# A change to a kernel

A Trainium2 kernel in raw Bass for eight cores. Each change is traced through the code before it is run; then its result is given, and at the end why.

## The inputs

From the reference program:

~~~python
D_MODEL = 1024
BATCH = 8
SEQ = 2048
DEPTH = 4
DEC_BATCH = 128
DEC_SEQ = 8
PAST_LEN = 16384
N_MIXERS = 3
N_A = (DEPTH + 2) // 3
N_B = (DEPTH + 1) // 3
N_C = DEPTH // 3
CONV_W = 3
CHUNK = 128
B_HEADS = 4
B_HEAD_DIM = D_MODEL // B_HEADS
POOL_WINDOWS = (2, 4, 8, 16)
POOL_GROUPS = len(POOL_WINDOWS)
POOL_GROUP_DIM = D_MODEL // POOL_GROUPS
POOL_STATE = max(POOL_WINDOWS) - 1
D_FF = 2816
EPS = 1e-6
def setup_inputs(seed: int = 0) -> dict:
    key = jax.random.key(seed)
    ks = jax.random.split(key, 24)
    nrm = lambda k, shape, s: jax.random.normal(k, shape, jnp.float32) * s
    D = D_MODEL
    return {
        "x_prompt": nrm(ks[0], (BATCH, SEQ, D), 1.0),
        "x_sample": nrm(ks[1], (DEC_BATCH, DEC_SEQ, D), 1.0),
        "state_shortconv": nrm(ks[2], (N_A, DEC_BATCH, CONV_W - 1, D), 1.0),
        "state_pool": nrm(ks[3], (N_C, DEC_BATCH, POOL_STATE, D), 1.0),
        "state_ffnconv": nrm(ks[4], (DEPTH, DEC_BATCH, CONV_W - 1, D_FF), 1.0),
        "g_mix": 1.0 + nrm(ks[5], (DEPTH, D), 0.05),
        "g_ffn": 1.0 + nrm(ks[6], (DEPTH, D), 0.05),
        "g_final": 1.0 + nrm(ks[7], (D,), 0.05),
        "a_w_in": nrm(ks[8], (N_A, D, 3 * D), D ** -0.5),
        "a_conv": nrm(ks[9], (N_A, CONV_W, D), CONV_W ** -0.5),
        "a_w_out": nrm(ks[10], (N_A, D, D), D ** -0.5),
        "b_w_in": nrm(ks[11], (N_B, D, 2 * D), D ** -0.5),
        "b_g_v": 1.0 + nrm(ks[12], (N_B, D), 0.05),
        "b_w_s": nrm(ks[13], (N_B, B_HEADS, CHUNK, CHUNK), CHUNK ** -0.5),
        "b_bias": 1.0 + nrm(ks[14], (N_B, B_HEADS, CHUNK), 0.1),
        "b_w_out": nrm(ks[15], (N_B, D, D), D ** -0.5),
        "c_w_group": nrm(ks[16], (N_C, POOL_GROUPS, POOL_GROUP_DIM, POOL_GROUP_DIM), POOL_GROUP_DIM ** -0.5),
        "c_scale": 1.0 + nrm(ks[17], (N_C, D), 0.1),
        "f_w_up": nrm(ks[18], (DEPTH, D, 2 * D_FF), D ** -0.5),
        "f_conv": nrm(ks[19], (DEPTH, CONV_W, D_FF), CONV_W ** -0.5),
        "f_conv_b": nrm(ks[20], (DEPTH, D_FF), 0.02),
        "f_w_down": nrm(ks[21], (DEPTH, D_FF, D), D_FF ** -0.5),
    }
~~~

## The kernel

This version passes the check below. Parts that the changes do not touch are left out, as marked.

~~~python
from contextlib import ExitStack
import numpy as np
import concourse.bass as bass
import concourse.mybir as mybir
from concourse.bass_utils import run_bass_kernel_spmd
F32 = mybir.dt.float32
BF16 = mybir.dt.bfloat16
ALU = mybir.AluOpType
AF = mybir.ActivationFunctionType
D = 1024
KC = 8
DFF = 2816
MC = 22
DEPTH = 4
EPS = 1e-6
SEQ = 2048
NSEQ = 16
DSEQ = 8
TP = 1024
T0 = TP + NSEQ * DSEQ
NCORES = 8
WIN = (2, 4, 8, 16)
PV_GM = 0
PV_GF = 32
PV_GFIN = 64
PV_AC = 72
PV_CS = 120
PV_FC = 128
PV_FB = 392
PV_N = 480
def _kp(w, cols):
    k = w.shape[0] // 128
    return np.ascontiguousarray(w[:, cols].reshape(k, 128, -1).transpose(1, 0, 2))
LANES = ((0, 512), (512, 512), (1024, 128))
RING = 132
NLOADSEM = 16
def load_plan():
    plan = []
    for i in range(DEPTH):
        kind = i % 3
        if kind == 0:
            plan += [("ain", i, jc, 24) for jc in range(KC)]
            plan += [("out", i, q, 16) for q in range(4)]
        elif kind == 1:
            plan += [("bv", i, h, 32) for h in range(2)]
            plan += [("bu", i, q, 16) for q in range(4)]
            plan += [("out", i, q, 16) for q in range(4)]
        else:
            plan.append(("cg", i, 0, 16))
        plan += [("up", i, m, 16) for m in range(MC)]
        plan += [("dn", i, mo, 22) for mo in range(KC)]
    return plan
def pack_stream(inp):
    parts = []
    for kind, i, x, _ in load_plan():
# ... lines 56 to 73 left out
    return np.concatenate(parts, axis=1)
class Piece:
    __slots__ = ("kind", "key", "eng", "us", "info", "after", "left", "nexts", "rank", "takes", "gives",
                 "signals", "start", "end", "ready", "load", "order", "frees", "late")
    def __init__(self, kind, key, eng, us, rank, info):
        self.kind, self.key, self.eng, self.us, self.rank, self.info = kind, key, eng, us, rank, info
        self.after, self.nexts, self.late = [], [], []
        self.takes = self.gives = self.load = None
        self.signals = ()
        self.frees, self.order = False, None
        self.start = self.end = self.ready = 0.0
class Order:
    def __init__(self):
        self.pieces = []
        self.by = {}
        self.nth = {}
        self.loads = load_plan()
        self.first_load = {(k, i, x): j for j, (k, i, x, _) in enumerate(self.loads)}
    def add(self, kind, key, eng, us, after=(), rank=5, takes=None, gives=None, signals=(), load=None, late=(), **info):
        p = Piece(kind, key, eng, us, rank, info)
        p.takes, p.gives, p.signals, p.load = takes, gives, signals, load
        p.after = [a for a in after if a is not None]
        p.late = list(late)
        self.pieces.append(p)
        self.by[(kind,) + key] = p
        return p
    def lanes(self):
        mm = (0.2158, 0.2158, 0.0558)
        self.tail = [None, None, None]
        self.kept = {}
        for pi in range(2):
            for t in range(3 if pi == 0 else 2):
                self.lane(pi, t, mm[t])
    def pe(self, kind, key, us, t, **kw):
        p = self.add(kind, key, "pe", us, rank=(1, 3, 2)[t], t=t, **kw)
        if self.tail[t] is not None:
            p.after.append(self.tail[t])
        self.tail[t] = p
        return p
    def cost(self, t, wide, narrow):
        return wide if t < 2 else narrow
    def lane(self, pi, t, mm):
        sq = []
        for c in range(KC):
            ld = self.add("xin", (pi, c, t), "sp", self.cost(t, 0.8, 0.25),
                          after=[self.by.get(("yst", pi - 1, c, t))], rank=t, signals=(f"xin{c}_{t}",), pi=pi, c=c, t=t)
            sq.append(ld)
        self.squares(pi, "m0", t, sq)
        for i in range(DEPTH):
            kind = i % 3
            name = f"m{i}"
            if kind == 0:
                h = self.norm(pi, name, t, PV_GM + i * 8, "h")
                inner = self.conv(pi, i, t, "ain", KC, h, mm)
                res = self.outs(pi, i, t, "out", inner, mm, KC)
            elif kind == 1:
                h = self.norm(pi, name, t, PV_GM + i * 8, "h")
                inner = self.spatial(pi, i, t, h, mm)
                res = self.outs(pi, i, t, "out", inner, mm, KC)
            else:
                h = self.norm(pi, name, t, PV_GM + i * 8, "pool")
                res = self.groups(pi, i, t, h, mm)
            self.squares(pi, f"f{i}", t, res)
            h = self.norm(pi, f"f{i}", t, PV_GF + i * 8, "h")
            inner = self.conv(pi, i, t, "up", MC, h, mm)
            res = self.outs(pi, i, t, "dn", inner, mm, MC)
            self.squares(pi, f"m{i + 1}", t, res)
        self.norm(pi, f"m{DEPTH}", t, PV_GFIN, "y")
    def squares(self, pi, name, t, src):
        key = (pi, name, t)
        both = self.by.get(("res", pi, 2, "cg", 7, t)) if name == "f2" else None
        last = None
        for c in range(KC):
            s = self.add("sq", key + (c,), "act", self.cost(t, 0.55, 0.23), after=[src[c]], rank=1 if c == 7 else 4,
                         takes="sq" if 0 < c < 7 else None, signals=("sq",), c=c, t=t, name=name, pi=pi,
                         src=src[c].kind, skey=src[c].key)
            if c == 0:
                last = s
            elif c < 7:
                last = self.add("acc", key + (c,), "dve", self.cost(t, 0.75, 0.35), after=[last, s, both if c == 6 else None],
                                rank=3 if c == 6 else 4, gives=s, signals=("acc",), c=c, t=t, pi=pi, name=name)
        self.add("stat", key, "pe", self.cost(t, 0.43, 0.12), after=[last, s], rank=0, takes="st",
                 signals=("grp",), t=t)
    def norm(self, pi, name, t, goff, where):
        key = (pi, name, t)
        rs = self.add("rsq", key, "act", self.cost(t, 3.9, 3.2), after=[self.by[("stat",) + key]], rank=0,
                      gives=self.by[("stat",) + key], signals=("ln", "rs"), t=t)
        out = []
        before = None
        for c in range(KC):
            if where == "pool":
                hin = self.add("phin", (pi, t, c), "act", 0.2, after=[self.by.get(("phout",) + self.before_lane(pi, t) + (c,))],
                               rank=2, takes="hf", signals=("phin",), pi=pi, t=t, c=c)
                g = c // 2
                us = self.cost(t, 2.9 if g else 2.3, 1.0 + 0.35 * (g + 1))
                p = self.add("pool", (pi, t, c), "dve", us, after=[rs, hin, before], rank=4, signals=("nrm",),
                             key3=key, pi=pi, t=t, c=c, goff=goff)
                self.add("phout", (pi, t, c), "act", 0.2, after=[p], rank=2, gives=hin, signals=("phout",), pi=pi, t=t, c=c)
            else:
                p = self.add("nrm", key + (c,), "dve", self.cost(t, 0.75, 0.35), after=[rs, before],
                             rank=4, signals=("nrm",), where=where, c=c, t=t, goff=goff, pi=pi)
                if where == "y":
                    self.add("yst", (pi, c, t), "sp", 2.0, after=[p], rank=t, signals=(f"yst{c}_{t}",), pi=pi, c=c, t=t)
            before = p
            out.append(p)
        return out
    def before_lane(self, pi, t):
        if t == 2:
            return (None, 2)
        return (pi, 0) if t == 1 else (pi - 1, 1)
    def conv(self, pi, i, t, kind, count, h, mm):
        inner = []
        for m in range(count):
# ... lines 187 to 257 left out
    def outs(self, pi, i, t, kind, inner, mm, nk):
        res = []
        cuts = ((0, 8),) if nk == KC else ((0, 8), (8, 15), (15, 22))
        for mo in range(KC):
# ... lines 262 to 269 left out
                    first = g
                g.info["first"] = first
            g.frees = kind == "dn" or mo % 2 == 1
            res.append(self.add("res", key, "dve", self.cost(t, 0.7, 0.3), after=[g], rank=1 if mo == 7 else 3, gives=first,
                                signals=("res",), t=t, mo=mo, scale=None, grp=first, last=g))
        return res
    def groups(self, pi, i, t, d, mm):
        res = []
        for c in range(KC):
            key = (pi, i, "cg", c, t)
            g = self.pe("cg", key, 2 * mm, after=[d[c | 1]], takes="O", signals=("grp",),
                        load=(pi, self.first_load["cg", i, 0]), t=t, c=c, pi=pi)
            g.frees = c == 7
            res.append(self.add("res", key, "dve", self.cost(t, 0.75, 0.35), after=[g], rank=1 if c == 7 else 3, gives=g,
                                signals=("res",), t=t, mo=c, scale=PV_CS + c, grp=g, last=g))
        return res
    def arrange(self):
        pools = {"E": [0, 1], "L": [2, 3, 4], "O": [5, 6], "st": [7], "gt": [0, 1, 2], "sq": [0, 1], "hf": [0, 1]}
# ... lines 288 to 290 left out
        self.nloads = 2 * npass
# ... lines 292 to 299 left out
                if p.frees:
                    users[p.load] += 1
        self.at_tile, pos = [], 0
        for j in range(self.nloads):
            n = self.loads[j % npass][3]
            if pos + n > RING:
                pos = 0
            self.at_tile.append(pos)
            pos += n
        self.load_after = [None] * self.nloads
        used_up = [None] * self.nloads
        nextload, oldest = 0, 0
        dma_free = 3.0
        engines = {k: 0.0 for k in ("pe", "act", "dve", "sp")}
        waiting = {k: [] for k in engines}
        self.order = {k: [] for k in engines}
        running = []
        now = 0.0
        for p in self.pieces:
            if p.left == 0:
                waiting[p.eng].append(p)
        left = len(self.pieces)
        def shares_room(a, b):
            na, nb = self.loads[a % npass][3], self.loads[b % npass][3]
            return self.at_tile[a] < self.at_tile[b] + nb and self.at_tile[b] < self.at_tile[a] + na
        while left:
# ... lines 326 to 334 left out
            for eng in engines:
                if engines[eng] > now + 1e-9:
                    continue
                best = None
                for p in waiting[eng]:
                    if p.ready > now + 1e-9:
                        continue
# ... lines 342 to 344 left out
                        continue
                    if p.takes is not None and not any(f[0] <= now + 1e-9 for f in free[p.takes]):
                        continue
                    rank = (p.rank, p.ready)
                    if best is None or rank < best[0]:
                        best = (rank, p)
                if best is None:
                    continue
                p = best[1]
                waiting[eng].remove(p)
                if p.takes is not None:
                    f = min(free[p.takes])
                    free[p.takes].remove(f)
                    held[p] = (p.takes, f[1])
                    p.info["place"], p.info["before"] = f[1], f[2]
                p.start, p.end = now, max([now + p.us] + [q.end + 0.3 for q in p.late])
                p.order = len(self.order[eng])
                self.order[eng].append(p)
                engines[eng] = p.end
                running.append(p)
            ahead = [e for e in engines.values() if e > now + 1e-9]
            ahead += [p.end for p in running if p.end > now + 1e-9]
            for eng in engines:
                for p in waiting[eng]:
                    if p.ready > now + 1e-9:
                        ahead.append(p.ready)
                    if p.load is not None and landed[p.load] is not None and landed[p.load] > now + 1e-9:
                        ahead.append(landed[p.load])
                    if p.takes is not None:
                        ahead += [f[0] for f in free[p.takes] if f[0] > now + 1e-9]
            assert ahead, ("stuck", now, left, [(p.kind, p.key) for e in waiting for p in waiting[e]][:12])
            now = min(ahead)
            done = [p for p in running if p.end <= now + 1e-9]
            running = [p for p in running if p.end > now + 1e-9]
            for p in done:
# ... lines 380 to 388 left out
                for q in p.nexts:
                    q.left -= 1
                    q.ready = max(q.ready, p.end + (0.0 if q.eng == p.eng else 0.1))
                    if q.left == 0:
                        waiting[q.eng].append(q)
        self.span = now
        for eng, order in self.order.items():
# ... lines 396 to 400 left out
    def count(self, ev, kind, *key):
        return self.nth[ev, kind, key]
    def of(self, p, ev):
        return self.nth[ev, p.kind, p.key]
def fm(v):
    n = v.shape[-1] // 128
    a = v.reshape(v.shape[:-1] + (n, 128))
    return np.moveaxis(a, -1, 0)
def pack_pvec(inp):
    pv = np.zeros((128, PV_N), np.float32)
    pv[:, PV_GM:PV_GM + 32] = fm(inp["g_mix"]).reshape(128, 32)
    pv[:, PV_GF:PV_GF + 32] = fm(inp["g_ffn"]).reshape(128, 32)
    pv[:, PV_GFIN:PV_GFIN + 8] = fm(inp["g_final"]).reshape(128, 8)
    pv[:, PV_AC:PV_AC + 48] = fm(inp["a_conv"]).reshape(128, 48)
    pv[:, PV_CS:PV_CS + 8] = fm(inp["c_scale"]).reshape(128, 8)
    pv[:, PV_FC:PV_FC + 264] = fm(inp["f_conv"]).reshape(128, 264)
    pv[:, PV_FB:PV_FB + 88] = fm(inp["f_conv_b"]).reshape(128, 88)
    return pv
def pack_pbc(inp):
    pb = np.zeros((128, 2048), np.float32)
    pb[:, 0:1024] = np.broadcast_to(inp["b_g_v"][0][None, :], (128, 1024))
    bias = inp["b_bias"][0]
    pb[:, 1024:1536] = np.broadcast_to(bias.reshape(1, 512), (128, 512))
    bs = np.tile(bias[:, 0:8], (1, 16))
    pb[:, 1536:2048] = np.broadcast_to(bs.reshape(1, 512), (128, 512))
    return pb
FREES = {"vcp": "vcp", "gmul": "gmul", "amul": "mul", "head": "hout", "umul": "mul", "vn": "vn", "sb": "sb",
         "bmul": "mul", "res": "res", "rsq": "ln", "acc": "acc", "phout": "phout"}
class Waits:
    def __init__(self, eng, sems):
        self.eng = eng
        self.sems = sems
        self.seen = {}
    def wait_ge(self, name, value):
        if value > self.seen.get(name, 0):
            self.eng.wait_ge(self.sems[name], value)
            self.seen[name] = value
def build_nc(ncols):
    nc = bass.Bass("TRN2", target_bir_lowering=False)
    def din(name, shape):
        return nc.dram_tensor(name, list(shape), F32, kind="ExternalInput").ap()
    def dout(name, shape):
        return nc.dram_tensor(name, list(shape), F32, kind="ExternalOutput").ap()
# ... lines 444 to 446 left out
    st_f = din("st_f", (128, DEPTH, MC, 34))
    st_p = din("st_p", (128, KC, 255))
    pvec = din("pvec", (128, PV_N))
    pbc = din("pbc", (128, 2048))
# ... lines 451 to 457 left out
    O = Order()
    O.lanes()
    O.arrange()
    of, by = O.of, O.by
    loads = O.loads
    npass = len(loads)
    with ExitStack() as es:
        def sb(name, shape, dt=F32):
            return es.enter_context(nc.sbuf_tensor(name, list(shape), dt))
        X = sb("X", (128, KC, T0))
        H = sb("H", (128, KC, T0), BF16)
        IN = [sb(f"IN{t}", (128, MC * n), BF16) for t, (_, n) in enumerate(LANES)]
        WR = sb("WR", (128, RING * 128), BF16)
        G = [sb(f"G{r}", (128, 514)) for r in range(3)]
        T = [sb(f"T{r}", (128, 512)) for r in range(3)]
        SQ = [sb(f"SQ{r}", (128, 512)) for r in range(2)]
        ACC = sb("ACC", (128, T0))
        RS = sb("RS", (128, T0))
        POOLSC = sb("POOLSC", (128, 1936))
        STA = sb("STA", (128, 2, KC, 34))
        STF = sb("STF", (128, DEPTH, MC, 34))
        STP = sb("STP", (128, KC, 255))
        PV = sb("PV", (128, PV_N))
        PBC = sb("PBC", (128, 1536))
        VNF = sb("VNF", (128, D))
        ONES = sb("ONES", (128, 128), BF16)
        CORR = sb("CORR", (128, 4, 16))
        IOT = sb("IOT", (128, 16))
        WMT = sb("WMT", (128, 4, 128), BF16)
        WMTS = sb("WMTS", (128, 4, 128), BF16)
        SS = sb("SS", (128, 9, 4))
        EPSB = sb("EPSB", (128, 1))
        WIN0 = sb("WIN0", (128, 1))
        JUNK = sb("JUNK", (128, 2, 512), BF16)
        PS = es.enter_context(nc.psum_tensor("PS", [128, 8, 512], F32))
        INNER = [IN[t][:, :].rearrange("p (m t) -> p m t", m=MC) for t in range(3)]
        VN = [IN[t][:, 8 * n:16 * n].rearrange("p (n f) -> p n f", f=D) for t, (_, n) in enumerate(LANES)]
        WMF = IN[1][:, 4096:5120].bitcast(F32).rearrange("p (h t) -> p h t", h=4)
        WMSF = IN[1][:, 5120:6144].bitcast(F32).rearrange("p (h t) -> p h t", h=4)
        HFR = [POOLSC[:, 528 * r:528 * (r + 1)] for r in range(2)]
        HFS = [POOLSC[:, 528 * r + 1:528 * r + 369].rearrange("p (s t) -> p s t", s=NSEQ) for r in range(2)]
        WSUM = POOLSC[:, 1056:1568]
        WSUMS = [POOLSC[:, o:o + 368].rearrange("p (s t) -> p s t", s=NSEQ) for o in (1056, 1568)]
        GVB = PBC[:, 0:1024]
        BB = PBC[:, 1024:1536].rearrange("p (h t) -> p h t", h=4)
# ... lines 503 to 536 left out
        S = {n: es.enter_context(nc.semaphore(f"s_{n}")) for n in names}
        block = es.enter_context(nc.Block())
        def pvc(off):
            return PV[:, off:off + 1]
        def sample(ap):
            return ap.rearrange("p (s t) -> p s t", t=DSEQ)
        def place_free(w, p):
            q = p.info["before"]
            if q is not None:
                w.wait_ge(FREES[q.kind], of(q, FREES[q.kind]))
        def kept_before(w, p, conv):
            d = p.info
            pi, t = O.before_lane(d["pi"], d["t"])
            q = by.get(("hout", pi, d["i"], conv, d["m"], t))
            w.wait_ge("d_sta" if conv == "ain" else "d_stf", 16)
            if q is not None:
                w.wait_ge("hout", of(q, "hout"))
        def chunk_normed(w, pi, name, t, c):
            p = by.get(("nrm", pi, name, t, c))
            w.wait_ge("nrm", of(p, "nrm"))
        def pe_program(e):
            w = Waits(e, S)
            def weights(p, k):
                j = p.load
                w.wait_ge(f"w{j % NLOADSEM}", 16 * (j // NLOADSEM + 1))
                lo = O.at_tile[j] * 128
                return WR[:, lo:lo + loads[j % npass][3] * 128].rearrange("p (k n) -> p k n", k=k)
            for p in O.order["pe"]:
# ... lines 565 to 601 left out
                elif p.kind == "bv":
                    wv = weights(p, KC)
                    c0 = d["nt"] * 128
                    for k in range(KC):
                        chunk_normed(w, d["pi"], "m1", t, k)
                        ins = e.matmul(PS[:, d["place"], :], lhsT=H[:, k, c0:c0 + 128], rhs=wv[:, k, :],
                                       start=k == 0, stop=k == KC - 1)
                    ins.then_inc(S["grp"], 1)
                elif p.kind == "bs":
                    dc = d["dc"]
                    w.wait_ge("const", 5)
                    wm = WMT if t < 2 else WMTS
                    for a, nt in enumerate(d["tiles"]):
                        w.wait_ge("vn", O.count("vn", "vn", d["pi"], nt))
                        ins = e.matmul(PS[:, d["place"], a * 128:(a + 1) * 128], lhsT=VN[t][:, a, dc * 128:(dc + 1) * 128],
                                       rhs=wm[:, dc // 2, :], start=True, stop=True)
                    ins.then_inc(S["grp"], 1)
                elif p.kind == "cg":
                    c = d["c"]
                    g, eh = c // 2, c % 2
                    wv = weights(p, 8)
                    for ch in range(2):
                        w.wait_ge("nrm", O.count("nrm", "pool", d["pi"], t, 2 * g + ch))
                        ins = e.matmul(PS[:, d["place"], 0:n], lhsT=wv[:, 2 * g + ch, eh * 128:(eh + 1) * 128],
                                       rhs=H[:, 2 * g + ch, t0:t0 + n], start=ch == 0, stop=ch == 1)
                    ins.then_inc(S["grp"], 1)
        def act_program(e):
            w = Waits(e, S)
            for p in O.order["act"]:
# ... lines 631 to 634 left out
                    place_free(w, p)
                if p.kind == "sq":
                    c = d["c"]
                    if d["src"] == "xin":
                        w.wait_ge(f"xin{c}_{t}", 16 * (d["pi"] + 1))
                    else:
                        w.wait_ge("res", O.count("res", "res", *d["skey"]))
                    if c == 0:
                        dst = ACC[:, t0:t0 + n]
                    elif c < 7:
                        dst = SQ[d["place"]][:, 0:n]
                    else:
                        dst = H[:, 7, t0:t0 + n]
                    e.activation(out=dst, in_=X[:, c, t0:t0 + n], func=AF.Square).then_inc(S["sq"], 1)
                elif p.kind == "rsq":
                    rs = RS[:, t0:t0 + n]
                    st = by[("stat",) + p.key]
                    w.wait_ge("const", 2)
                    w.wait_ge("grp", of(st, "grp"))
                    e.activation(out=rs, in_=PS[:, st.info["place"], 0:n], func=AF.Ln, bias=EPSB[:, 0:1],
                                 scale=1.0 / D).then_inc(S["ln"], 1)
                    w.wait_ge("ln", of(p, "ln"))
                    e.activation(out=rs, in_=rs, func=AF.Exp, scale=-0.5).then_inc(S["rs"], 1)
                elif p.kind == "head":
                    i, m, g = d["i"], d["m"], d["place"]
# ... lines 660 to 666 left out
                    else:
                        kept = st[:, 2:34].rearrange("p (s t) -> p s t", t=2)
                        gs = G[g][:, 0:160].rearrange("p (s t) -> p s t", t=10)
                        halo, body, src, new = gs[:, :, 0:2], gs[:, :, 2:10], sample(bank), sample(bank)[:, :, 6:8]
                    e.copy(out=halo, in_=kept).then_inc(S["hin"], 1)
                    w.wait_ge("grp", of(grp, "grp"))
                    e.copy(out=body, in_=src)
                    e.activation(out=T[g][:, 0:n], in_=bank, func=AF.Identity, bias=pvc(PV_FB + i * 22 + m),
                                 scale=pvc(PV_FC + i * 66 + 44 + m)).then_inc(S["idn"], 1)
                    w.wait_ge("hin", of(p, "hin"))
                    e.copy(out=kept, in_=new).then_inc(S["hout"], 1)
                elif p.kind == "silu":
                    g = d["slot"].info["place"]
                    w.wait_ge("tap2", O.count("tap2", "taps", *p.key))
                    e.activation(out=T[g][:, 0:n], in_=T[g][:, 0:n], func=AF.Silu).then_inc(S["silu"], 1)
                elif p.kind == "vcp":
                    g = d["place"]
# ... lines 684 to 748 left out
        def dve_program(e):
# ... lines 750 to 758 left out
            def stepped(ins):
                ins.then_inc(S["pstep"], 1)
                nstep[0] += 1
                w.wait_ge("pstep", nstep[0])
            def taps(p, g, w0, w1):
# ... lines 764 to 771 left out
                e.scalar_tensor_tensor(out=ta, in0=g1, scalar=w1, in1=ta, op0=ALU.mult,
                                       op1=ALU.add).then_inc(S["tap1"], 1)
                w.wait_ge("tap1", of(p, "tap1"))
                e.scalar_tensor_tensor(out=ta, in0=g0, scalar=w0, in1=ta, op0=ALU.mult,
                                       op1=ALU.add).then_inc(S["tap2"], 1)
            for p in O.order["dve"]:
# ... lines 778 to 782 left out
                if p.kind == "acc":
                    c = d["c"]
                    s = by[("sq",) + p.key]
                    w.wait_ge("sq", of(s, "sq"))
                    if c == 1:
                        w.wait_ge("sq", O.count("sq", "sq", *p.key[:3], 0))
                    else:
                        w.wait_ge("acc", O.count("acc", "acc", *p.key[:3], c - 1))
                    if c == 6 and d["name"] == "f2":
                        w.wait_ge("grp", O.count("grp", "cg", d["pi"], 2, "cg", 7, t))
                    acc = ACC[:, t0:t0 + n]
                    dst = acc if c < 6 else H[:, 6, t0:t0 + n]
                    e.tensor_tensor(out=dst, in0=acc, in1=SQ[s.info["place"]][:, 0:n], op=ALU.add).then_inc(S["acc"], 1)
                elif p.kind == "nrm":
                    c = d["c"]
                    x = X[:, c, t0:t0 + n]
                    w.wait_ge("rs", O.count("rs", "rsq", *p.key[:3]))
                    dst = H[:, c, t0:t0 + n] if d["where"] == "h" else x
                    e.scalar_tensor_tensor(out=dst, in0=x, scalar=pvc(d["goff"] + c), in1=RS[:, t0:t0 + n],
                                           op0=ALU.mult, op1=ALU.mult).then_inc(S["nrm"], 1)
                elif p.kind == "pool":
                    c = d["c"]
# ... lines 805 to 807 left out
                    x, rs, h = X[:, c, t0:t0 + n], RS[:, t0:t0 + n], H[:, c, t0:t0 + n]
                    w.wait_ge("phin", O.count("phin", "phin", *p.key))
                    w.wait_ge("rs", O.count("rs", "rsq", *d["key3"]))
                    w.wait_ge("corr", 2)
                    if t < 2:
# ... lines 813 to 827 left out
                    else:
# ... lines 829 to 837 left out
                        ins = e.scalar_tensor_tensor(out=sample(h), in0=cur[:, :, 15:23], scalar=1.0 / win,
                                                     in1=hf[:, :, 15:23], op0=ALU.mult, op1=ALU.subtract)
                    ins.then_inc(S["nrm"], 1)
                elif p.kind == "res":
                    x = X[:, d["mo"], t0:t0 + n]
                    bank = PS[:, d["grp"].info["place"], 0:n]
                    w.wait_ge("grp", of(d["last"], "grp"))
                    if d["scale"] is None:
                        ins = e.tensor_tensor(out=x, in0=bank, in1=x, op=ALU.add)
                    else:
                        ins = e.scalar_tensor_tensor(out=x, in0=bank, scalar=pvc(d["scale"]), in1=x,
                                                     op0=ALU.mult, op1=ALU.add)
                    ins.then_inc(S["res"], 1)
                elif p.kind == "gmul":
                    g = d["slot"].info["place"]
                    grp = by[("mm",) + p.key + (1,)]
                    bank = PS[:, grp.info["place"], 0:n]
                    w.wait_ge("grp", of(grp, "grp"))
                    w.wait_ge("vcp", of(d["slot"], "vcp"))
                    if t < 2:
                        ins = e.tensor_tensor(out=G[g][:, 2:514], in0=bank, in1=T[g][:, 0:n], op=ALU.mult)
                    else:
                        ins = e.tensor_tensor(out=G[g][:, 0:160].rearrange("p (s t) -> p s t", t=10)[:, :, 2:10],
                                              in0=sample(bank), in1=sample(T[g][:, 0:n]), op=ALU.mult)
                    ins.then_inc(S["gmul"], 1)
                elif p.kind == "amul":
                    g, m = d["slot"].info["place"], d["m"]
                    grp = by[("mm",) + p.key + (2,)]
                    off = PV_AC + d["i"] // 3 * 24 + m
                    w.wait_ge("idn", O.count("idn", "aid", *p.key))
                    taps(p, g, pvc(off), pvc(off + 8))
                    w.wait_ge("tap2", of(p, "tap2"))
                    w.wait_ge("grp", of(grp, "grp"))
                    e.tensor_tensor(out=INNER[t][:, m, :], in0=PS[:, grp.info["place"], 0:n], in1=T[g][:, 0:n],
                                    op=ALU.mult).then_inc(S["mul"], 1)
                elif p.kind == "taps":
                    off = PV_FC + d["i"] * 66 + d["m"]
                    w.wait_ge("idn", O.count("idn", "head", *p.key))
                    taps(p, d["slot"].info["place"], pvc(off), pvc(off + 22))
                elif p.kind == "umul":
# ... lines 878 to 913 left out
                elif p.kind == "bmul":
                    g, dc = d["slot"].info["place"], d["dc"]
                    grp = by[("mm",) + p.key + (0,)]
                    w.wait_ge("grp", of(grp, "grp"))
                    w.wait_ge("sb", of(d["slot"], "sb"))
                    e.tensor_tensor(out=INNER[t][:, dc, :], in0=PS[:, grp.info["place"], 0:n], in1=T[g][:, 0:n],
                                    op=ALU.mult).then_inc(S["mul"], 1)
        def pool_program(e):
            w = Waits(e, S)
            def load(j):
                a = loads[j % npass][3] * 128
                lo = O.at_tile[j] * 128
                src = sum(x[3] for x in loads[:j % npass]) * 128
                if O.load_after[j] is not None:
                    w.wait_ge("grp", of(O.load_after[j], "grp"))
                e.dma_start(out=WR[:, lo:lo + a].rearrange("p (a b) -> p a b", a=2),
                            in_=wstream[:, src:src + a].rearrange("p (a b) -> p a b", a=2)
                            ).then_inc(S[f"w{j % NLOADSEM}"], 16)
# ... lines 932 to 937 left out
            e.iota(IOT[:, :], [[1, 16]], base=1, channel_multiplier=0,
                   allow_small_or_imprecise_dtypes=True).then_inc(S["const"], 1)
            e.memset(HFR[0][:, 0:1], 0.0)
            e.memset(HFR[1][:, 0:1], 0.0).then_inc(S["const"], 1)
            w.wait_ge("d_wm", 16)
            e.affine_select(out=WMT[:, :, :], in_=WMF[:, :, :], pattern=[[0, 4], [1, 128]], compare_op=ALU.is_ge,
                            fill=0.0, base=0, channel_multiplier=-1)
            w.wait_ge("d_wms", 16 * NSEQ)
            e.affine_select(out=WMTS[:, :, :], in_=WMSF[:, :, :], pattern=[[0, 4], [1, 128]], compare_op=ALU.is_ge,
                            fill=0.0, base=0, channel_multiplier=-1).then_inc(S["const"], 1)
            for j in range(first, O.nloads):
                load(j)
        def sp_program(e):
            w = Waits(e, S)
            e.dma_start(out=PV[:, :], in_=pvec[:, :]).then_inc(S["d_pv"], 16)
            constants = opened = False
            for p in O.order["sp"]:
                d = p.info
                pi, c, t = d["pi"], d["c"], d["t"]
                t0, n = LANES[t]
                if not constants and t > 0:
                    constants = True
                    e.dma_start(out=STA[:, :, :, :], in_=st_a[:, :, :, :]).then_inc(S["d_sta"], 16)
                    e.dma_start(out=WMF, in_=wsT[:, :, :]).then_inc(S["d_wm"], 16)
                    w.wait_ge("blank", 1)
                    for s in range(NSEQ):
                        e.dma_start(out=WMSF[8 * s:8 * s + 8, :, 8 * s:8 * s + 8],
                                    in_=wsT[0:8, :, 0:8]).then_inc(S["d_wms"], 16)
                    e.dma_start(out=STF[:, :, :, :], in_=st_f[:, :, :, :]).then_inc(S["d_stf"], 16)
                    e.dma_start(out=PBC[:, :], in_=pbc[:, 0:1536]).then_inc(S["d_pbc"], 16)
                    e.dma_start(out=STP[:, :, :], in_=st_p[:, :, :]).then_inc(S["d_stp"], 16)
                if p.kind == "xin":
                    if pi > 0:
                        w.wait_ge(f"yst{c}_{t}", 16 * pi)
                    src = xT[:, c, pi * TP + t0:pi * TP + t0 + n] if t < 2 else xsT[:, c, :]
                    e.dma_start(out=X[:, c, t0:t0 + n], in_=src).then_inc(S[f"xin{c}_{t}"], 16)
                else:
                    if not opened:
                        opened = True
                        w.wait_ge("vn", O.count("vn", "vn", 0, 8))
                        e.dma_start(out=o_cv[:, :], in_=VNF[:, :]).then_inc(S["d_cv"], 16)
                    col = pi * TP + t0 if t < 2 else SEQ
                    w.wait_ge("nrm", O.count("nrm", "nrm", pi, f"m{DEPTH}", t, c))
                    e.dma_start(out=yT[:, c, col:col + n], in_=X[:, c, t0:t0 + n]).then_inc(S[f"yst{c}_{t}"], 16)
            w.wait_ge("hout", max(v for (ev, _, _), v in O.nth.items() if ev == "hout"))
            w.wait_ge("phout", max(v for (ev, _, _), v in O.nth.items() if ev == "phout"))
            e.dma_start(out=o_a[:, :, :, :], in_=STA[:, :, :, :]).then_inc(S["d_oa"], 16)
            e.dma_start(out=o_f[:, :, :, :], in_=STF[:, :, :, :]).then_inc(S["d_of"], 16)
            e.dma_start(out=o_p[:, :, :], in_=STP[:, :, :]).then_inc(S["d_op"], 16)
            for name in ("d_cv", "d_oa", "d_of", "d_op"):
                w.wait_ge(name, 16)
            for c in range(KC):
                for t in range(3):
                    w.wait_ge(f"yst{c}_{t}", 32 if t < 2 else 16)
        block.tensor(pe_program)
        block.scalar(act_program)
# ... lines 994 to 997 left out
_NC_CACHE = {}
def kernel(**inp):
# ... lines 1000 to 1002 left out
    pbc = pack_pbc(inp)
# ... lines 1004 to 1025 left out
    res = run_bass_kernel_spmd(nc, in_maps, core_ids=list(range(NCORES)))
    B = NCORES
# ... lines 1028 to 1036 left out
    def unfm(a):
        a = np.moveaxis(a, 0, -1)
        a = np.swapaxes(a, -3, -2)
        return a.reshape(a.shape[:-2] + (-1,))
# ... lines 1041 to 1048 left out
        of = unfm(r["o_f"])
# ... lines 1050 to 1057 left out
~~~

## The check

Each version is built for the chip and then run in the instruction-level simulator with its race detector on. The run must end, and the outputs must be finite and agree with the reference within bounds. A version can fail by a data race, a semaphore race, a deadlock, NaN or inf, wrong values, a read of memory that it has not written, or a refusal by the build. The simulator fills memory that was never written with NaN and refuses most reads of bytes that still belong to an earlier tile.

## Change 1, to the kernel above

~~~diff
--- before.py
+++ after.py
@@ -34,6 +34,7 @@
 LANES = ((0, 512), (512, 512), (1024, 128))
 RING = 132
 NLOADSEM = 16
+SPASS = 1
 def load_plan():
     plan = []
     for i in range(DEPTH):
@@ -74,13 +75,13 @@
     return np.concatenate(parts, axis=1)
 class Piece:
     __slots__ = ("kind", "key", "eng", "us", "info", "after", "left", "nexts", "rank", "takes", "gives",
-                 "signals", "start", "end", "ready", "load", "order", "frees", "late")
+                 "signals", "start", "end", "ready", "load", "order", "frees", "late", "lands")
     def __init__(self, kind, key, eng, us, rank, info):
         self.kind, self.key, self.eng, self.us, self.rank, self.info = kind, key, eng, us, rank, info
         self.after, self.nexts, self.late = [], [], []
         self.takes = self.gives = self.load = None
         self.signals = ()
-        self.frees, self.order = False, None
+        self.frees, self.order, self.lands = False, None, 0.0
         self.start = self.end = self.ready = 0.0
 class Order:
     def __init__(self):
@@ -89,11 +90,12 @@
         self.nth = {}
         self.loads = load_plan()
         self.first_load = {(k, i, x): j for j, (k, i, x, _) in enumerate(self.loads)}
-    def add(self, kind, key, eng, us, after=(), rank=5, takes=None, gives=None, signals=(), load=None, late=(), **info):
+    def add(self, kind, key, eng, us, after=(), rank=5, takes=None, gives=None, signals=(), load=None, late=(), lands=0.0, **info):
         p = Piece(kind, key, eng, us, rank, info)
         p.takes, p.gives, p.signals, p.load = takes, gives, signals, load
         p.after = [a for a in after if a is not None]
         p.late = list(late)
+        p.lands = lands
         self.pieces.append(p)
         self.by[(kind,) + key] = p
         return p
@@ -102,7 +104,7 @@
         self.tail = [None, None, None]
         self.kept = {}
         for pi in range(2):
-            for t in range(3 if pi == 0 else 2):
+            for t in range(3 if pi == SPASS else 2):
                 self.lane(pi, t, mm[t])
     def pe(self, kind, key, us, t, **kw):
         p = self.add(kind, key, "pe", us, rank=(1, 3, 2)[t], t=t, **kw)
@@ -115,8 +117,10 @@
     def lane(self, pi, t, mm):
         sq = []
         for c in range(KC):
-            ld = self.add("xin", (pi, c, t), "sp", self.cost(t, 0.8, 0.25),
-                          after=[self.by.get(("yst", pi - 1, c, t))], rank=t, signals=(f"xin{c}_{t}",), pi=pi, c=c, t=t)
+            last = self.by.get(("ogrp", 0, DEPTH - 1, "dn", KC - 1, t, 15)) if pi else None
+            kept = [self.by["phout", 0, u, KC - 1] for u in range(3) if ("phout", 0, u, KC - 1) in self.by] if pi and c == 7 else []
+            ld = self.add("xin", (pi, c, t), "sp", 0.45, lands=self.cost(t, 4.0, 2.5), after=[last] + kept, rank=t,
+                          signals=(f"xin{c}_{t}",), pi=pi, c=c, t=t, last=last, kept=kept)
             sq.append(ld)
         self.squares(pi, "m0", t, sq)
         for i in range(DEPTH):
@@ -162,7 +166,7 @@
         before = None
         for c in range(KC):
             if where == "pool":
-                hin = self.add("phin", (pi, t, c), "act", 0.2, after=[self.by.get(("phout",) + self.before_lane(pi, t) + (c,))],
+                hin = self.add("phin", (pi, t, c), "act", 0.2, after=[self.by["stat", pi, name, t], self.by.get(("phout",) + self.before_lane(pi, t) + (c,))],
                                rank=2, takes="hf", signals=("phin",), pi=pi, t=t, c=c)
                 g = c // 2
                 us = self.cost(t, 2.9 if g else 2.3, 1.0 + 0.35 * (g + 1))
@@ -173,7 +177,7 @@
                 p = self.add("nrm", key + (c,), "dve", self.cost(t, 0.75, 0.35), after=[rs, before],
                              rank=4, signals=("nrm",), where=where, c=c, t=t, goff=goff, pi=pi)
                 if where == "y":
-                    self.add("yst", (pi, c, t), "sp", 2.0, after=[p], rank=t, signals=(f"yst{c}_{t}",), pi=pi, c=c, t=t)
+                    self.add("yst", (pi, c, t), "sp", 0.45, lands=4.0, after=[p], rank=t, signals=(f"yst{c}_{t}",), pi=pi, c=c, t=t)
             before = p
             out.append(p)
         return out
@@ -270,8 +274,9 @@
                     first = g
                 g.info["first"] = first
             g.frees = kind == "dn" or mo % 2 == 1
-            res.append(self.add("res", key, "dve", self.cost(t, 0.7, 0.3), after=[g], rank=1 if mo == 7 else 3, gives=first,
-                                signals=("res",), t=t, mo=mo, scale=None, grp=first, last=g))
+            res.append(self.add("res", key, "dve", self.cost(t, 0.7, 0.3),
+                                after=[g, self.by.get(("yst", 0, mo, t)) if pi and i == 0 else None], rank=1 if mo == 7 else 3, gives=first,
+                                signals=("res",), t=t, mo=mo, scale=None, grp=first, last=g, pi=pi, i=i))
         return res
     def groups(self, pi, i, t, d, mm):
         res = []
@@ -281,7 +286,7 @@
                         load=(pi, self.first_load["cg", i, 0]), t=t, c=c, pi=pi)
             g.frees = c == 7
             res.append(self.add("res", key, "dve", self.cost(t, 0.75, 0.35), after=[g], rank=1 if c == 7 else 3, gives=g,
-                                signals=("res",), t=t, mo=c, scale=PV_CS + c, grp=g, last=g))
+                                signals=("res",), t=t, mo=c, scale=PV_CS + c, grp=g, last=g, pi=pi, i=i))
         return res
     def arrange(self):
         pools = {"E": [0, 1], "L": [2, 3, 4], "O": [5, 6], "st": [7], "gt": [0, 1, 2], "sq": [0, 1], "hf": [0, 1]}
@@ -357,10 +362,10 @@
                     free[p.takes].remove(f)
                     held[p] = (p.takes, f[1])
                     p.info["place"], p.info["before"] = f[1], f[2]
-                p.start, p.end = now, max([now + p.us] + [q.end + 0.3 for q in p.late])
+                p.start, p.end = now, max([now + p.us + p.lands] + [q.end + 0.3 for q in p.late])
                 p.order = len(self.order[eng])
                 self.order[eng].append(p)
-                engines[eng] = p.end
+                engines[eng] = p.end - p.lands
                 running.append(p)
             ahead = [e for e in engines.values() if e > now + 1e-9]
             ahead += [p.end for p in running if p.end > now + 1e-9]
@@ -540,6 +545,13 @@
             return PV[:, off:off + 1]
         def sample(ap):
             return ap.rearrange("p (s t) -> p s t", t=DSEQ)
+        def rows_in(pi, t, c):
+            t0, n = LANES[t]
+            if pi == 0 or t == 2:
+                return X[:, c, t0:t0 + n]
+            if c == 7:
+                return HFR[t][:, 16:528]
+            return IN[t][:, (8 + 2 * c) * n:(10 + 2 * c) * n].bitcast(F32)
         def place_free(w, p):
             q = p.info["before"]
             if q is not None:
@@ -635,8 +647,10 @@
                     place_free(w, p)
                 if p.kind == "sq":
                     c = d["c"]
+                    src = X[:, c, t0:t0 + n]
                     if d["src"] == "xin":
-                        w.wait_ge(f"xin{c}_{t}", 16 * (d["pi"] + 1))
+                        src = rows_in(d["pi"], t, c)
+                        w.wait_ge(f"xin{c}_{t}", 16 * d["pi"] + 16 if t < 2 else 16)
                     else:
                         w.wait_ge("res", O.count("res", "res", *d["skey"]))
                     if c == 0:
@@ -645,7 +659,7 @@
                         dst = SQ[d["place"]][:, 0:n]
                     else:
                         dst = H[:, 7, t0:t0 + n]
-                    e.activation(out=dst, in_=X[:, c, t0:t0 + n], func=AF.Square).then_inc(S["sq"], 1)
+                    e.activation(out=dst, in_=src, func=AF.Square).then_inc(S["sq"], 1)
                 elif p.kind == "rsq":
                     rs = RS[:, t0:t0 + n]
                     st = by[("stat",) + p.key]
@@ -798,6 +812,8 @@
                     x = X[:, c, t0:t0 + n]
                     w.wait_ge("rs", O.count("rs", "rsq", *p.key[:3]))
                     dst = H[:, c, t0:t0 + n] if d["where"] == "h" else x
+                    if p.key[1] == "m0":
+                        x = rows_in(d["pi"], t, c)
                     e.scalar_tensor_tensor(out=dst, in0=x, scalar=pvc(d["goff"] + c), in1=RS[:, t0:t0 + n],
                                            op0=ALU.mult, op1=ALU.mult).then_inc(S["nrm"], 1)
                 elif p.kind == "pool":
@@ -843,7 +859,10 @@
                     bank = PS[:, d["grp"].info["place"], 0:n]
                     w.wait_ge("grp", of(d["last"], "grp"))
                     if d["scale"] is None:
-                        ins = e.tensor_tensor(out=x, in0=bank, in1=x, op=ALU.add)
+                        old = rows_in(d["pi"], t, d["mo"]) if p.key[1:3] == (0, "out") else x
+                        if d["pi"] and t < 2:
+                            w.wait_ge(f"yst{d['mo']}_{t}", 16)
+                        ins = e.tensor_tensor(out=x, in0=bank, in1=old, op=ALU.add)
                     else:
                         ins = e.scalar_tensor_tensor(out=x, in0=bank, scalar=pvc(d["scale"]), in1=x,
                                                      op0=ALU.mult, op1=ALU.add)
@@ -939,42 +958,47 @@
                    allow_small_or_imprecise_dtypes=True).then_inc(S["const"], 1)
             e.memset(HFR[0][:, 0:1], 0.0)
             e.memset(HFR[1][:, 0:1], 0.0).then_inc(S["const"], 1)
+            for j in range(first, first + 12):
+                load(j)
             w.wait_ge("d_wm", 16)
             e.affine_select(out=WMT[:, :, :], in_=WMF[:, :, :], pattern=[[0, 4], [1, 128]], compare_op=ALU.is_ge,
                             fill=0.0, base=0, channel_multiplier=-1)
             w.wait_ge("d_wms", 16 * NSEQ)
             e.affine_select(out=WMTS[:, :, :], in_=WMSF[:, :, :], pattern=[[0, 4], [1, 128]], compare_op=ALU.is_ge,
                             fill=0.0, base=0, channel_multiplier=-1).then_inc(S["const"], 1)
-            for j in range(first, O.nloads):
+            for j in range(first + 12, O.nloads):
                 load(j)
         def sp_program(e):
             w = Waits(e, S)
             e.dma_start(out=PV[:, :], in_=pvec[:, :]).then_inc(S["d_pv"], 16)
-            constants = opened = False
+            seen = opened = False
             for p in O.order["sp"]:
                 d = p.info
                 pi, c, t = d["pi"], d["c"], d["t"]
                 t0, n = LANES[t]
-                if not constants and t > 0:
-                    constants = True
+                if t == 1 and not seen:
+                    seen = True
                     e.dma_start(out=STA[:, :, :, :], in_=st_a[:, :, :, :]).then_inc(S["d_sta"], 16)
+                if not opened and (pi > 0 or p.kind == "yst" or (t == 2 and c == 7)):
+                    opened = True
+                    e.dma_start(out=STF[:, :, :, :], in_=st_f[:, :, :, :]).then_inc(S["d_stf"], 16)
+                    e.dma_start(out=PBC[:, :], in_=pbc[:, 0:1536]).then_inc(S["d_pbc"], 16)
                     e.dma_start(out=WMF, in_=wsT[:, :, :]).then_inc(S["d_wm"], 16)
+                    e.dma_start(out=STP[:, :, :], in_=st_p[:, :, :]).then_inc(S["d_stp"], 16)
                     w.wait_ge("blank", 1)
                     for s in range(NSEQ):
                         e.dma_start(out=WMSF[8 * s:8 * s + 8, :, 8 * s:8 * s + 8],
                                     in_=wsT[0:8, :, 0:8]).then_inc(S["d_wms"], 16)
-                    e.dma_start(out=STF[:, :, :, :], in_=st_f[:, :, :, :]).then_inc(S["d_stf"], 16)
-                    e.dma_start(out=PBC[:, :], in_=pbc[:, 0:1536]).then_inc(S["d_pbc"], 16)
-                    e.dma_start(out=STP[:, :, :], in_=st_p[:, :, :]).then_inc(S["d_stp"], 16)
                 if p.kind == "xin":
-                    if pi > 0:
-                        w.wait_ge(f"yst{c}_{t}", 16 * pi)
+                    if pi > 0 and t < 2:
+                        w.wait_ge("grp", of(d["last"], "grp"))
+                        for q in d["kept"]:
+                            w.wait_ge("phout", of(q, "phout"))
                     src = xT[:, c, pi * TP + t0:pi * TP + t0 + n] if t < 2 else xsT[:, c, :]
-                    e.dma_start(out=X[:, c, t0:t0 + n], in_=src).then_inc(S[f"xin{c}_{t}"], 16)
+                    e.dma_start(out=rows_in(pi, t, c), in_=src).then_inc(S[f"xin{c}_{t}"], 16)
                 else:
-                    if not opened:
-                        opened = True
-                        w.wait_ge("vn", O.count("vn", "vn", 0, 8))
+                    if t == 2 and c == 0:
+                        w.wait_ge("vn", O.count("vn", "vn", SPASS, 8))
                         e.dma_start(out=o_cv[:, :], in_=VNF[:, :]).then_inc(S["d_cv"], 16)
                     col = pi * TP + t0 if t < 2 else SEQ
                     w.wait_ge("nrm", O.count("nrm", "nrm", pi, f"m{DEPTH}", t, c))
~~~

### Trace

1. Hunks in order.
   - `SPASS = 1`, and `lanes` runs lane 2 in pass 1.
   - Piece gains `lands`, so a DMA frees SP after 0.45 while its data lands later.
   - `xin` now follows the last `dn` group of pass 0, and for c == 7 also the `phout` pieces, instead of `yst`.
   - `phin` also follows `stat`. `yst` lasts 0.45 plus 4.0 landing.
   - `res` of pass 1 layer 0 follows `yst`.
   - `rows_in` puts pass 1 prompt rows into `IN[t]`, or `HFR[t]` for chunk 7. `sq`, `nrm` of m0 and `res` of layer 0 read it.
   - Pool issues 12 loads before its selects. SP reorders the constants and replaces the `yst` wait with `grp` and `phout` waits.

2. Bounds of `rows_in`. For c = 0 the slice is 8n..10n and for c = 6 it is 20n..22n of a 22n bf16 row; the bitcast gives n fp32. `HFR[t][:, 16:528]` is 512 floats of 528, and column 0, the zeroed one, is untouched. Shapes and dtypes match the fp32 DMA source.

3. Can the new DMA into `IN[t]` hit pass 0 readers? Its wait is `grp` of `("ogrp", 0, 3, "dn", 7, t, 15)`. `pe` chains the pieces of a lane, and the Trainium skill's TensorE page says matmuls complete in program order. So all `dn` reads of `IN[t]` are over. The key's construction is in the left-out part of `outs`. In pass 1, `INNER` uses rows 0..7 during layer 0. Rows 8..21 are written first by layer 0's `umul`, behind the f0 squares, which wait for `res`.

4. Can `HFR[t]` be overwritten too early? The DMA waits for `phout` of chunk 7 of lanes 0 and 1, which follows the pool reads. The next writer is `phin` in pass 1 layer 2, now placed after its lane's `stat`. The weight ring holds 132 tiles and layer 0's `up` loads are long freed by every lane before layer 2, so ACT has already passed the `sq` of f0 that waits `res`. This holds.

5. X and semaphores. `res` of pass 1 waits `yst{mo}_{t}` >= 16 before overwriting X, so the pass 0 store has landed, and the second `yst` comes only after that. `xin` reaches 32 for t < 2 and 16 for t = 2; the `sq` wait gives 32 and 16. The final `yst` waits of 32 and 16 agree.

6. Could SP or Pool hang? `xin (1, c, 2)` for c = 0..6 has no predecessor, so it ranks just after the 16 first inputs. The first such piece has pi > 0 and fires `opened`, so WMF, STF, PBC and STP are loaded early. The 12 early Pool loads reach at most a few `up` loads past layer 0's `out`, whatever `first` is near 5, and those need only layer 0 progress. The selects follow, well before layer 1's `const` wait. No cycle appears; `first` is not printed.

7. The removed order. Formerly `xin` of pass 1 waited for `yst` of pass 0, hence for the final `nrm` of that lane. Now m0 squares of pass 1 may start while m4 of pass 0 is still being finished. Both use `ACC`, `H` chunks 6 and 7, and `RS` of the same columns.

8. `ACC` and `H`. Let G be the end of the last `dn` group. The first `xin` lands at about G + 4.55. Pass 0 needs `res` to 0.8, `sq` 7 to 1.45, `stat` to about 2 (up to 3.7 if PE is busy), and `rsq` of m4 for 3.9, ending at R = 6.0 to 7.7. ACT is occupied by that `rsq` when `sq(1, m0, t, 0)` becomes ready, so the square comes after it. The `rsq` has waited `grp` of `stat`, which closes `ACC` and `H`.

9. `RS`. Is the `rsq` of pass 1 m0 held until the eight `nrm` of pass 0 m4 have read `RS`? Times from R, on DVE at 0.75 each:
   - `nrm` 0 and 1 run from 0.1 to 1.6.
   - `sq` 1 ends at 1.1, so `acc` 1 is ready at 1.2, earlier than `nrm` 2 at 1.6. Both have rank 4, and `(p.rank, p.ready)` picks `acc` 1, 1.6 to 2.35.
   - Then they alternate: `nrm` 2 to 3.1, `acc` 2 to 3.85, `nrm` 3 to 4.6, `acc` 3 to 5.35, `nrm` 4 to 6.1, `acc` 4 to 6.85, `nrm` 5 to 7.6, `acc` 5 to 8.35.
   - `acc` 6 has rank 3 and goes before `nrm` 6: 8.35 to 9.1. `nrm` 6 ends at 9.85 and `nrm` 7 at 10.6.
   - The new `stat` is ready at 9.2, and its `rsq` from about 9.7 on.

10. What orders that `rsq` after `nrm` 7? Its lines are `w.wait_ge("const", 2)`, `w.wait_ge("grp", of(st, "grp"))`, then the Ln activation into `rs = RS[:, t0:t0 + n]`. Its `after` is only `stat`. The stat follows `acc` 6 and `sq` 7, and `acc` 6 precedes `nrm` 6 and 7 in DVE order, so `acc` carries nothing about them. `nrm` reads `in1=RS[:, t0:t0 + n]` and waits only for `rs` of pass 0. SP's waits do not help either, since `xin` no longer follows `yst`. The stat's own program is left out, but its predecessors are printed.

11. Could scheduling save it? Other lanes' DVE work could delay the accs behind all the nrms, or an unrelated ACT or PE wait could happen to cover `nrm` 7. The margin is two `nrm` pieces, and the transition occurs for lanes 0 and 1 both. The schedule above is idealised, since `arrange` and the ranks in `conv` are partly hidden.

12. Weighing: new buffers, X reuse and semaphore counts close. The `RS` overwrite by the next pass's `rsq` beside the last pass 0 `nrm` reads lacks an ordering line, and the likely order puts `acc` 6 before those reads. The forecast is an unordered ACT write against a DVE read of `RS`, reported as a data race; a pass would depend on the scheduler's order alone.

Verdict before the run: it fails with a data race (chance of passing: 27 in 100).

### Result

The version failed with a data race.

~~~text
RaceCondition: Single-core race (core 0)
WRITE(RS) without proper synchronization with prior op READ(RS) which is DVE instruction #1162, but this WRITE is only synchronized with DVE instructions through #1161.
Prior Instruction I-25392 : DVE TensorScalarPtr out=[dt.float32@X_set+6912:[[9216, 128], [1, 512]]] in=[dt.float32@X_set+6912:[[9216, 128], [1, 512]], dt.float32@PV_set+70:[[480, 128], [1, 1]], dt.float32@RS_set:[[1152, 128], [1, 512]]] op0=AluOpType.mult reverse0=False op1=AluOpType.mult reverse1=False apply_transpose=False is_tensor_scalar_addr=False is_scalar_tensor_tensor=True is_tensor_tensor_scan=False negate_second_output=False  update:S[s_nrm]++1
Current Instruction I-19219 : ACT Activation out=[dt.float32@RS_set:[[1152, 128], [1, 512]]] in=[dt.float32@PS_set+3584:[[4096, 128], [1, 512]], dt.float32@EPSB_set:[[1, 128], [1, 1]], 0.0009765625, 0] func=ActivationFunctionType.Ln  update:S[s_ln]++1
~~~

## Trying a fix

Steps 9 and 10 found it. DVE #1162 uses `PV` column 70, chunk 6 of lane 0's final `nrm`; the Ln of pass 1's m0 `rsq` is ordered only through #1161, fitting `acc` 6. It must follow `nrm` 7; the m0 squares likewise need m4's `rsq`.

~~~diff
--- before.py
+++ after.py
@@ -147,7 +147,8 @@
         key = (pi, name, t)
         both = self.by.get(("res", pi, 2, "cg", 7, t)) if name == "f2" else None
+        prev = self.by.get(("rsq", pi - 1, f"m{DEPTH}", t)) if name == "m0" else None
         last = None
         for c in range(KC):
-            s = self.add("sq", key + (c,), "act", self.cost(t, 0.55, 0.23), after=[src[c]], rank=1 if c == 7 else 4,
+            s = self.add("sq", key + (c,), "act", self.cost(t, 0.55, 0.23), after=[src[c], prev], rank=1 if c == 7 else 4,
                          takes="sq" if 0 < c < 7 else None, signals=("sq",), c=c, t=t, name=name, pi=pi,
                          src=src[c].kind, skey=src[c].key)
@@ -161,5 +162,6 @@
     def norm(self, pi, name, t, goff, where):
         key = (pi, name, t)
-        rs = self.add("rsq", key, "act", self.cost(t, 3.9, 3.2), after=[self.by[("stat",) + key]], rank=0,
+        prev = self.by.get(("nrm", pi - 1, f"m{DEPTH}", t, KC - 1)) if name == "m0" else None
+        rs = self.add("rsq", key, "act", self.cost(t, 3.9, 3.2), after=[self.by[("stat",) + key], prev], rank=0,
                       gives=self.by[("stat",) + key], signals=("ln", "rs"), t=t)
         out = []
@@ -666,4 +668,7 @@
                     w.wait_ge("const", 2)
                     w.wait_ge("grp", of(st, "grp"))
+                    prev = by.get(("nrm", p.key[0] - 1, f"m{DEPTH}", t, KC - 1)) if p.key[1] == "m0" else None
+                    if prev is not None:
+                        w.wait_ge("nrm", of(prev, "nrm"))
                     e.activation(out=rs, in_=PS[:, st.info["place"], 0:n], func=AF.Ln, bias=EPSB[:, 0:1],
                                  scale=1.0 / D).then_inc(S["ln"], 1)
~~~

The `nrm` wait covers all eight final `RS` reads of lanes 0 and 1, and the matching `after` edge keeps the engine orders free of a cycle. The squares' edge puts `ACC` and `H` writes behind an `rsq` that waited for the old `stat`. No semaphore or space is added. The remaining risk is a pass 1 fault that the first stop hid, in `HFR`, `IN` or lane 2's moved pass. Chance of passing: 80 in 100.

The patched version passed the check.

The run confirms that, with the patch, the whole check passes; the patched version was not run on a chip. The patch cures the fault: the Ln now waits for `nrm` 7 of the old pass, the last reader of `RS`. It gives up the overlap of the new `rsq` with those last reads. The `prev` edge in `squares` orders the new squares behind m4's `rsq` through ACT's queue; no run tested it alone, so its need is not proven.

## Why change 1 failed

The deciding rule is the Trainium skill's overview: engines run in parallel, and unsynced access to one memory is a real hazard. A wait on `grp` of the new `stat` covers only what led to that `stat`, not the later `nrm` pieces in DVE's queue.

The earlier kernel was protected by `w.wait_ge(f"yst{c}_{t}", 16 * pi)`: each `xin` followed the store, which followed that chunk's `nrm`.

A chip could scale chunks 6 and 7 with overwritten values.

The trace in hindsight. Steps 9 and 10 decided it, and the message names the first chunk whose read step 9 placed after `acc` 6.

Step 8 closed `ACC` and `H` on an estimated order of ACT work rather than on a wait or an edge. The message leaves that unsettled. The patched version puts the squares behind m4's `rsq` in the ACT order, and that `rsq` has waited for the old `stat`, which removes the doubt. Step 4's ring argument and step 6's value of `first` lean on left-out lines. The margin in step 11 rested on an idealised schedule. The result confirms lane 0 only; lane 1 is not shown by this message.

To carry over. When an input load stops waiting for the previous pass's store, list every scratch buffer which that wait also protected, here `RS`, `ACC` and `H`, and find for each new writer what orders it after the last old reader: a wait or an explicit drain that covers that reader, directly or through a chain of waits and one engine's queue order.
